# A change to a kernel

A Trainium2 kernel in raw Bass. Each change is traced through the code before it is run; then its result is given, and at the end why.

## The inputs

From the reference program:

~~~python
D_MODEL = 1024
BATCH = 1
SEQ = 256
DEPTH = 1
CHUNK = 64
CONV_CH = D_MODEL
CONV_K = 31
D_INNER = 2 * D_MODEL
HEAD_DIM = 64
N_HEADS = D_INNER // HEAD_DIM
N_GROUPS = 8
HEADS_PER_GROUP = N_HEADS // N_GROUPS
D_STATE = 128
SSM_CONV_K = 4
XBC_CH = D_INNER + 2 * N_GROUPS * D_STATE
FFN_HIDDEN = ((8 * D_MODEL // 3 + 255) // 256) * 256
RMS_EPS = 1e-6
LN_EPS = 1e-5
OFF_Z = 2 * CONV_CH
OFF_XBC = OFF_Z + D_INNER
OFF_DT = OFF_XBC + XBC_CH
OFF_GATE = OFF_DT + N_HEADS
IN_COLS = OFF_GATE + 2 * D_MODEL
LRU_HEADS = 16
LRU_HEAD_DIM = 64
D_LRU = LRU_HEADS * LRU_HEAD_DIM
SC_GROUPS = 8
SC_GROUP_DIM = 64
D_SC = SC_GROUPS * SC_GROUP_DIM
D_MIX = D_LRU + D_SC
D_IN = 2 * D_LRU + 3 * D_SC
LRU_CONV_WIDTH = 4
SC_CONV_WIDTH = 3
RG_C = 8.0
D_FF = 3 * D_MODEL
FFN_CONV_WIDTH = 3
EPS = 1e-6
_drawn_inputs = setup_inputs
def setup_inputs(seed=0):
    out = dict(first_inputs(seed))
    for name, value in second_inputs(seed + 1).items():
        if name != "x":
            out[name + "_2"] = value
    return out
def setup_inputs(seed=0):
    import zlib
    import numpy as np
    out = dict(_drawn_inputs(seed))
    spreads = {}
    factors = {'gate_b': 8.0,
     'glu_b': 4.783,
     'conv_ln_b': 5.726,
     'conv_pw_b': 3.452,
     'ssm_conv_b': 2.689,
     'norm1_g_2': 5.926,
     'lru_conv_b_2': 27.568,
     'lru_ba_2': 64.0,
     'lru_bx_2': 64.0,
     'norm2_g_2': 46.376,
     'final_g_2': 7.493}
    for name, (base, spread) in spreads.items():
        noise = np.random.default_rng([zlib.crc32(name.encode()), seed]).standard_normal(out[name].shape)
        drawn = base * np.exp(spread * noise) if base else spread * noise
        out[name] = jnp.asarray(drawn.astype(out[name].dtype))
    for name, factor in factors.items():
        out[name] = (out[name] * factor).astype(out[name].dtype)
    return out
~~~

## The kernel

This version passes the check below. Parts that the changes do not touch are left out, as marked.

~~~python
from contextlib import ExitStack
import numpy as np
import concourse.bass as bass
from concourse import mybir
F32 = mybir.dt.float32
F32R = mybir.dt.float32r
ALU = mybir.AluOpType
ACT = mybir.ActivationFunctionType
P = 128
T = 256
D = 1024
KD = D // P
TT = T // P
PIECE = 8 * P
RING = 8
# ... lines 16 to 23 left out
HPG = HEADS // GROUPS
HD = 64
D_INNER = 2 * D
SSM_K = 4
FFN = 2816
KF = FFN // P
# ... lines 30 to 32 left out
LRU_K = 4
# ... lines 34 to 36 left out
FFN_K = 3
# ... lines 38 to 52 left out
UP1 = MIX0 + KD
DOWN1 = UP1 + 2 * KF
LRUX0 = DOWN1 + KF
# ... lines 56 to 62 left out
NATIVE = frozenset(GLU_NATIVE) | frozenset([LOOP0 + 8 * i + n for i in range(GROUPS - 1) for n in OUT_AT]) | frozenset(range(TAIL0, PW0))
LOW_AT = (1, 4, 7)
LOW = [LOOP0 + 8 * i + n for i in range(GROUPS - 1) for n in LOW_AT if LOOP0 + 8 * i + n < GATES0 + LEAD]
# ... lines 66 to 71 stand in the diff
          ("ffn_pre_g", KD), ("ffn_post_g", KD), ("norm1_g_2", KD), ("lru_conv_w_2", KD * LRU_K),
          ("lru_conv_b_2", KD), ("lru_ba_2", KD), ("lru_bx_2", KD), ("lru_lambda_2", KD),
          ("sc_conv_w_2", KSC * SC_K), ("norm2_g_2", KD), ("ffn_conv_w_2", 2 * KF2 * FFN_K),
# ... lines 75 to 103 left out
def split_order(p, turn=0):
    return sum(q not in NATIVE and q not in LOW for q in range(p)) + 1 + (6 - len(LOW_AT) if p < GATES0 else 8) * turn
# ... lines 106 to 110 left out
        self.sem, self.n, self.turn = sem, 0, None
    def value(self):
        return self.n if self.turn is None else self.n + self.per * self.turn
    def up(self, instruction):
        instruction.then_inc(self.sem, 1)
        self.n += 1
        return self.value()
# ... lines 118 to 122 left out
def hybrid_kernel(nc, x_in, weights, params_in, w_dt, lru_w, consts, out):
    cs_dram = nc.dram_tensor("cs_dram", [HEADS + HPG, T], F32).ap()
    stack = ExitStack()
    with stack:
        def sb(name, shape, dt=F32, scope=stack):
            return scope.enter_context(nc.sbuf_tensor(name, shape, dt))
        def sem(name):
            return stack.enter_context(nc.semaphore(name))
        raw = sb("raw", [P, RING, PIECE])
        w_hi = sb("w_hi", [P, RING, PIECE], F32R)
        w_lo = sb("w_lo", [P, RING, PIECE], F32R)
        x = sb("x", [P, KD, T])
        h = sb("h", [P, KD, 2 * T], F32R)
        h_lo, h_hi = h[:, :, 0:T], h[:, :, T:2 * T]
        par = sb("par", [P, NPAR])
# ... lines 138 to 147 stand in the diff
        ident = cst[:, 0:P]
        ones = cst[:, P:2 * P]
        mask = cst[:, 2 * P:5 * P]
        s1 = ExitStack()
        v = sb("v", [P, KD, PAD + T], scope=s1)
        acc = sb("acc", [P, KD, T], scope=s1)
        s1.close()
        s2 = ExitStack()
# ... lines 156 to 160 left out
        m_wide = sb("m_wide", [P, KD, T])
# ... lines 162 to 181 left out
        s3.close()
        s4 = ExitStack()
# ... lines 184 to 189 stand in the diff
        a_t = sb("a_t", [P, KD, T], scope=s5)
        th = sb("th", [P, KD, T], scope=s5)
# ... lines 192 to 194 left out
        sc_sum = sb("sc_sum", [P, T], scope=s5)
        u2 = sb("u2", [P, 2, LRU_K - 1 + T], scope=s5)
        bias_x = sb("bias_x", [P, KD], scope=s5)
        s5.close()
# ... lines 199 to 206 left out
        rs, rs2 = mean[:, :], sq_sum[:, 1, :]
        A = [stack.enter_context(nc.psum_tensor(f"A{i}", [P, 512], F32)) for i in range(4)]
        B = stack.enter_context(nc.psum_tensor("B", [P, 4, 512], F32))
        sums = A[3][:, 0:TT]
        rstd = A[3][:, T:2 * T]
# ... lines 212 to 225 left out
        UP1_BANKS = [A[n][:, 0:T] for n in range(4)] + [B[:, n, 0:T] for n in (1, 2, 0, 3)]
        UP2_BANKS = [B[:, n, 0:T] for n in range(3)] + [A[0][:, 0:T], B[:, 3, 0:T]] + [A[n][:, 0:T] for n in (1, 2, 3)]
        weighted_hi, weighted_lo = hid_hi[:, 2 * KD:3 * KD, :], hid_lo[:, 2 * KD:3 * KD, :]
        early_up = m_wide[:, 0:4, :]
        UP1_WIDE = [A[n][:, :] for n in range(4)] + [B[:, n, :] for n in (1, 2, 0, 3)]
        up1_sums, up1_rstd = B[:, 3, 0:TT], B[:, 3, T:2 * T]
        DVE_OUT = 6
        pool_rstd = B[:, 2, T:2 * T]
        DOWN_BANKS = [B[:, n, :] for n in (1, 2, 0, 3)] + [A[n][:, :] for n in range(4)]
        down_sums, down_rstd = B[:, 1, 0:TT], B[:, 1, T:2 * T]
# ... lines 236 to 241 stand in the diff
            return A[2][:, (c % 2) * T:(c % 2 + 1) * T]
        def sc_bank(n):
# ... lines 244 to 250 left out
        hi_ready, lo_ready, pieces_done = sem("hi_ready"), sem("lo_ready"), sem("pieces_done")
# ... lines 252 to 255 left out
        mean_ready, scale_ready, rstd_ready = sem("mean_ready"), sem("scale_ready"), sem("rstd_ready")
        staged, stage_hi, operand_ready = sem("staged"), sem("stage_hi"), sem("operand_ready")
        act_steps, dve_steps, pool_steps = sem("act_steps"), sem("dve_steps"), sem("pool_steps")
        dt_raw_ready, dt_raw_used, cs_ready, tok_psum, scale_read = (
            sem("dt_raw_ready"), sem("dt_raw_used"), sem("cs_ready"), sem("tok_psum"), sem("scale_read"))
        gates_ready, rs_ready, rs2_ready, scaled = sem("gates_ready"), sem("rs_ready"), sem("rs2_ready"), sem("scaled")
# ... lines 262 to 270 left out
        m_copied = sem("m_copied")
# ... lines 272 to 275 left out
        copied, xp_ready, bd_ready, bd_drained, a_ready, m2_ready, mult_ready, gelu_ready = (
            sem("copied"), sem("xp_ready"), sem("bd_ready"), sem("bd_drained"), sem("a_ready"), sem("m2_ready"),
# ... lines 278 to 283 left out
        half_copied, up_half = sem("half_copied"), sem("up_half")
        output_done = sem("output_done")
# ... lines 286 to 291 stand in the diff
            return par[:, bass.ds(c + AT[name], 1)]
        block = stack.enter_context(nc.Block())
        @block.sync
        def _(sp_):
# ... lines 296 to 298 left out
            def load_first_piece(half_w, landed):
                at = slice(half_w * PIECE // 2, (half_w + 1) * PIECE // 2)
                sp_.dma_start(raw[:, 0, at], weights[0, :, 0, at]).then_inc(landed, 16)
# ... lines 302 to 308 left out
            for p, src in enumerate(stream_order()):
# ... lines 310 to 313 left out
                if p >= RING:
                    if p - RING in NATIVE:
                        sp_.wait_ge(pieces_done, p - RING + 1)
                    elif p - RING in LOW:
                        sp_.wait_ge(low_added[(p - RING - LOOP0) % RING], 16 * low_turn(p - RING))
                    else:
                        sp_.wait_ge(lo_ready, split_order(p - RING))
# ... lines 321 to 325 left out
            for c in range(0, DVE_OUT, 2):
                sp_.wait_ge(out_ready, c // 2 + 1)
                sp_.dma_start(out[:, c:c + 2, :], m_wide[:, c:c + 2, :]).then_inc(stored, 16)
            sp_.wait_ge(stored, 16 * (DVE_OUT // 2 + KD - DVE_OUT))
        @block.gpsimd
        def _(pool):
# ... lines 332 to 337 left out
            def rsqrt(n):
                pool.wait_ge(mean_ready, n)
                nc.gpsimd.tensor_tensor(scale[:, :], moment[:, :], half[:, :], ALU.pow).then_inc(scale_ready, 1)
# ... lines 341 to 366 left out
        def _(pe):
            mm = nc.tensor.matmul
            def tile(slot, j, hi, lo, dst, first, last, free=False):
                wh = w_hi[:, slot, j * P:(j + 1) * P]
                wl = w_lo[:, slot, j * P:(j + 1) * P]
                mm(dst, wh, lo, start=first, stop=False, skip_group_check=free)
                mm(dst, wh, hi, start=False, stop=False, skip_group_check=free)
                return mm(dst, wl, hi, start=False, stop=last, skip_group_check=free)
            def native_loaded(p, turn=0):
                pe.wait_ge(loaded[p % RING], 16 * (p // RING + 1) + 16 * turn)
            def native_piece(p, dst, operand, ready=None):
# ... lines 378 to 382 left out
                ins.then_inc(pieces_done, 1)
            def chunk_piece(p, turn, dst, hi, lo, operand=None):
                if p in LOW:
                    pe.wait_ge(low_added[(p - LOOP0) % RING], 16 * low_turn(p) + 16 * turn)
                else:
                    pe.wait_ge(lo_ready, split_order(p, turn))
# ... lines 389 to 392 left out
                ins.then_inc(pieces_done, 1)
            def wide_piece(p, turn, bank):
                pe.wait_ge(lo_ready, split_order(p, turn))
                for k in range(KD):
                    mm(bank, w_hi[:, p % RING, k * P:(k + 1) * P], h[:, k, :], start=k == 0, stop=False,
                       skip_group_check=True)
                    ins = mm(bank[:, 0:T], w_lo[:, p % RING, k * P:(k + 1) * P], h_hi[:, k, :], start=False,
                             stop=k == KD - 1, skip_group_check=True)
                ins.then_inc(pieces_done, 1)
# ... lines 402 to 404 left out
            def two_pieces(p, bank0, bank1, hi, lo, ready, n):
                pe.wait_ge(lo_ready, split_order(p + 1))
                for k in range(KD):
                    pe.wait_ge(ready, n + k + 1)
                    for j, bank in enumerate((bank0, bank1)):
                        ins = tile((p + j) % RING, k, hi[:, k, :], lo[:, k, :], bank, k == 0, k == KD - 1)
                        if k == KD - 1:
                            ins.then_inc(pieces_done, 1)
            def residual_sums(summed_n, squares_n, norm_bank):
                pe.wait_ge(squares_summed, summed_n)
                for t in range(TT):
                    mm(norm_bank[:, t:t + 1], sq_sum[:, 0, t * P:(t + 1) * P], ones[:, 0:1], start=t == 0, stop=False,
                       skip_group_check=True)
                pe.wait_ge(squares_ready, squares_n + KD)
                for t in range(TT):
                    ins = mm(norm_bank[:, t:t + 1], sq_wide[:, KD - 1, t * P:(t + 1) * P], ones[:, 0:1], start=False,
                             stop=True, skip_group_check=True)
                ins.then_inc(sums_ready, 1)
            def spread_residual(summed_n, norm_n, squares_n, bank, after=8, norm_bank=A[3]):
                residual_sums(summed_n, squares_n, norm_bank)
# ... lines 425 to 441 stand in the diff
                chunk_piece(p + 4, 0, banks[4], h_hi, h_lo)
                spread_scale(norm_n, norm_bank)
                chunk_piece(p + 5, 0, banks[5], h_hi, h_lo)
            def summed_squares(n, bank=A[3]):
                pe.wait_ge(squares_summed, n)
                for t in range(TT):
                    ins = mm(bank[:, t:t + 1], sq_sum[:, 0, t * P:(t + 1) * P], ones[:, 0:1], start=True, stop=True)
                ins.then_inc(sums_ready, 1)
            def spread_scale(n, bank=A[3]):
                pe.wait_ge(scale_ready, n)
                for t in range(TT):
                    ins = nc.tensor.transpose(bank[:, T + t * P:T + (t + 1) * P], scale[:, t:t + 1].to_broadcast([P, P]), ident)
                ins.then_inc(rstd_ready, 1)
            def stay_clocked(bank, n):
                for _ in range(n):
                    mm(bank, zero[:, :], zero[:, :].unsqueeze(1).to_broadcast([P, 4, P]), start=True, stop=True,
                       skip_group_check=True)
# ... lines 459 to 467 left out
            ins.then_inc(pieces_done, 1)
# ... lines 469 to 477 left out
            ins.then_inc(pieces_done, 1)
# ... lines 479 to 483 left out
            for c in range(1, KD):
                for j in range(2):
                    if c >= 2:
                        pe.wait_ge(pairs_drained, c - 1)
                    p, dst = GLU0 + 2 * c + j, A[2 * (c % 2) + j][:, 0:T]
# ... lines 489 to 532 left out
            def y_products(g):
                pe.wait_ge(m_ready, g + 1)
                for r in range(HPG):
                    rows = slice(HD * (r % 2), HD * (r % 2) + HD)
                    at = (r // 2) * T
# ... lines 538 to 549 left out
            def out_piece(p, turn, g, c, between=None):
                native_loaded(p, turn)
                pe.wait_ge(scale_read, g + 2)
                for m in range(KD):
                    if between is not None and m == KD // 2:
                        y_transposes(between)
                    ins = mm(acc_out(m), raw[:, p % RING, m * P:(m + 1) * P], yn[:, c, :], start=False, stop=False,
                             skip_group_check=True)
                ins.then_inc(pieces_done, 1)
# ... lines 559 to 599 left out
            two_pieces(MIX0, ring_bank(72), ring_bank(73), h_hi, h_lo, operand_ready, KD)
            for m in range(2, KD):
                if m < 3:
                    pe.wait_ge(mix_drained, KD - 2 + m)
# ... lines 604 to 610 stand in the diff
            chunk_piece(UP1 + 7, 0, UP1_BANKS[7], h_hi, h_lo)
            def ring_pair(j, turn):
                pe.wait_ge(staged, turn * 4 + (STAGED_FFN1 + j - 3))
                for half_ in range(2):
                    wide_piece(UP1 + 2 * j + half_, turn, UP1_WIDE[2 * (j % 4) + half_])
# ... lines 616 to 618 left out
            for j in range(UP1_TURNS * 4, KF):
                ring_pair(j, 0)
            def down_tile(slot, j, k, m, first, last):
# ... lines 622 to 625 left out
                return mm(DOWN_BANKS[m][:, 0:T], w_lo[:, slot, j * P:(j + 1) * P], hid_hi[:, k, :], start=False, stop=last,
                          skip_group_check=True)
            def down_turns(p, turns, operand, drained_by_now, drained_n):
                for n in range(turns * KD):
                    i, m = n // KD, n % KD
                    pe.wait_ge(lo_ready, split_order(p + n))
# ... lines 632 to 637 left out
                    ins.then_inc(pieces_done, 1)
            done1 = 3 * KD
            down_turns(DOWN1, 2, done1, staged, STAGED_FFN1 + KF - 3)
            for n in range(DOWN1_REST * KD):
                p = DOWN1 + 2 * KD + n // 8
                m, k = n // DOWN1_REST, n % DOWN1_REST
                if n % 8 == 0:
                    pe.wait_ge(lo_ready, split_order(p))
                if m == 0:
                    pe.wait_ge(operand_ready, done1 + 2 * KD + k + 1)
                ins = down_tile(p % RING, n % 8, 2 * KD + k, m, False, k == DOWN1_REST - 1)
                if n % 8 == 7:
# ... lines 650 to 656 stand in the diff
                if c == 0:
                    pe.wait_ge(lru_w_loaded, 48)
                    pe.wait_ge(copied, 3)
# ... lines 660 to 673 left out
            for n in range(3 * KSC):
                if n < 6:
                    pe.wait_ge(copied, n + 3 if n else 1)
# ... lines 677 to 682 left out
            for c in range(KD):
# ... lines 684 to 687 left out
                elif c >= 4:
                    pe.wait_ge(scaled, KF + c - 3)
                chunk_piece(LRUG0 + c, 0, GATE_BANKS[c % 4], h_hi, h_lo)
            ops += KD
            for n in range(KSC * KD):
                p = OUT2 + n // 8
                m, k = n // KSC, n % KSC
                if n % 8 == 0:
                    pe.wait_ge(lo_ready, split_order(p))
# ... lines 697 to 699 left out
                if n % 8 == 7:
                    ins.then_inc(pieces_done, 1)
            for m in range(KD):
                p = OUT2 + KSC + m
                pe.wait_ge(lo_ready, split_order(p))
# ... lines 705 to 751 left out
        def _(act):
# ... lines 753 to 815 left out
            def load_csrow(g):
                at = slice(g * HPG, (g + 1) * HPG) if isinstance(g, int) else bass.ds(g * HPG, HPG)
# ... lines 818 to 827 left out
            def first_taps(g, js=range(4)):
                act.wait_ge(drained, drained_by(g, 3))
                dyn = not isinstance(g, int)
                for j in js:
                    at = (g * 4 + j) * SSM_K + SSM_K - 1
# ... lines 833 to 897 left out
            def first_turn():
# ... lines 899 to 901 left out
                for n in range(6 + EARLY):
# ... lines 903 to 909 left out
                    if n in TURN_GATE:
                        drain_gate(TURN_GATE.index(n), n, p)
                    else:
                        drain_input(TURN_IN.index(n), n, p, 0)
# ... lines 914 to 927 left out
            def conv_operand(c):
                act.wait_ge(conv_norm, c + 1)
                F(acc[:, c, :], acc[:, c, :], ACT.Silu, bias=col("conv_ln_b", c)).then_inc(conv_operand_ready, 1)
                act.wait_ge(conv_operand_ready, c + 1)
                F(conv_hi[:, c, :], acc[:, c, :], ACT.Copy).then_inc(conv_high, 1)
            for n in range(2 * KD - EARLY):
                p = GATES0 + GATE_AT[n]
                drain_gate(EARLY + n, EARLY + n, p, ACT.Sigmoid if EARLY + n >= KD else ACT.Identity)
# ... lines 936 to 952 left out
            def mixed_high(m):
                act.wait_ge(mixed_ready, m + 1)
                F(h_hi[:, m, :], mixed[:, m, :], ACT.Copy).then_inc(stage_hi, 1)
# ... lines 956 to 959 left out
            mixed_high(KD - 2)
            mixed_high(KD - 1)
# ... lines 962 to 971 stand in the diff
                        split_hi(p + LEAD)
                    act.wait_ge(x_new, n + c + 1)
# ... lines 974 to 976 left out
            def scaled_operand(n, gain, norm_n, scale_of_token, ahead):
                for c in range(KD):
                    act.wait_ge(x_new, n + c + 1)
                    F(h_hi[:, c, :], x[:, c, :], ACT.Identity, scale=col(gain, c)).then_inc(stage_hi, 1)
                    F(sq_wide[:, c, 0:T], x[:, c, :], ACT.Square).then_inc(squares_ready, 1)
                for p in ahead:
                    split_hi(p)
                act.wait_ge(rstd_ready, norm_n)
                F(rs, scale_of_token, ACT.Copy).then_inc(rs_ready, 1)
            scaled_operand(0, "ffn_pre_g", 12, up1_rstd, range(UP1 + LEAD, UP1 + UP_LEAD))
            def ffn_pair(p, turn, n, dst):
                act.wait_ge(scaled, n - (STAGED_FFN1 - 1))
                F(stage2[:, (p // 2) % 2, :], stage2[:, (p // 2) % 2, :], ACT.Silu).then_inc(gate_ready, 1)
                split_hi(p + 1 + UP_LEAD, turn)
                act.wait_ge(staged, n + 1)
                F(dst, stage[:, (p // 2) % 2, :], ACT.Copy).then_inc(stage_hi, 1)
            def ffn_wide_pair(j, i, n, dst):
                p = UP1 + 2 * j
                for half_ in range(2):
                    act.wait_ge(pieces_done, p + half_ + 1 + 8 * i)
                    F(stage3[:, half_, :], UP1_WIDE[2 * (j % 4) + half_][:, T:2 * T],
                      ACT.Copy).then_inc(up_half, 1)
                    if 2 * j + half_ + UP_LEAD < 2 * KF + 8:
                        split_hi(p + half_ + UP_LEAD, i)
                    if half_ == 0:
                        act.wait_ge(scaled, n - (STAGED_FFN1 - 1))
                        F(stage2[:, j % 2, :], stage2[:, j % 2, :], ACT.Silu).then_inc(gate_ready, 1)
                act.wait_ge(staged, n + 1)
                F(dst, stage[:, j % 2, :], ACT.Copy).then_inc(stage_hi, 1)
            split_hi(UP1 + UP_LEAD)
            for j in range(4):
                ffn_pair(UP1 + 2 * j, 0, staged_n + j, hid_hi[:, j, :])
                if j < 3:
                    split_hi(UP1 + 2 * j + 2 + UP_LEAD)
# ... lines 1011 to 1014 left out
            for j in range(4 * UP1_TURNS, KF):
                ffn_wide_pair(j, 0, staged_n + j, hid_hi[:, j, :])
            staged_n += KF
# ... lines 1018 to 1023 stand in the diff
            for m in range(KD):
                if m == 0:
                    split_rest_hi(0)
                if ends_piece(m):
                    act.wait_ge(pieces_done, down1_done(m))
                else:
                    act.wait_ge(output_done, outputs_ended(m))
                if m == KD - 1:
                    copy_and_square(DOWN_BANKS[m][:, 0:T], m_wide[:, m, :], sq_wide[:, m, 0:T])
                else:
                    F(m_wide[:, m, :], DOWN_BANKS[m][:, T:2 * T], ACT.Copy).then_inc(half_copied, 1)
                    if m:
# ... lines 1036 to 1041 stand in the diff
            act.dma_start(bias_x[HD:P, :], params_in[0:HD, at]).then_inc(lru_w_loaded, 16)
            scaled_operand(KD, "norm1_g_2", 14, rstd, range(LRUX0 + LEAD, LRUX0 + LRU_LEAD))
            def lru_first_tap(c):
                act.wait_ge(copied, c + 1)
                F(xp[:, c, 0:T], u2[:, c % 2, LRU_K - 1:], ACT.Identity, scale=col("lru_conv_w_2", c * LRU_K + LRU_K - 1),
                  bias=col("lru_conv_b_2", c)).then_inc(lru_tap, 1)
            def lru_gates(c):
                act.wait_ge(bd_ready, c // 2 + 1)
                own.up(F(rg[:, c, :], gate_bank(c), ACT.Sigmoid, bias=col("lru_ba_2", c)))
# ... lines 1051 to 1073 left out
            F(th[:, :, :], th[:, :, :], ACT.Sqrt, scale=-1.0).then_inc(mult_ready, 1)
            for c in range(KD):
                act.wait_ge(scaled, KF + c + 1)
                F(stage2[:, c % 2, :], stage2[:, c % 2, :], ACT.Gelu_apprx_tanh).then_inc(gelu_ready, 1)
                if 1 <= c <= KSC:
                    act.wait_ge(sc_free, 1)
                    F(sc_hi[:, c - 1, :], sc[:, c - 1, :], ACT.Copy).then_inc(sc_high, 1)
                if c < LEAD:
                    split_hi(OUT2 + c)
            act.wait_ge(pieces_done, OUT2)
            for c in range(KD):
                act.wait_ge(lru_ready, c + 1)
                F(h_hi[:, c, :], lru[:, c, :], ACT.Copy).then_inc(stage_hi, 1)
            for c in range(KD):
# ... lines 1088 to 1091 left out
                F(weighted_hi[:, c, :], x[:, c, :], ACT.Identity, scale=col("norm2_g_2", c)).then_inc(stage_hi, 1)
# ... lines 1093 to 1099 left out
            def hid2_high(n, b):
                act.wait_ge(staged, n + (staged_n + 1))
                at = slice(n, n + 1) if isinstance(n, int) else bass.ds(n, 1)
# ... lines 1103 to 1106 left out
            def ffn2_pair(j, i, first=False, early=False):
# ... lines 1108 to 1110 left out
                for half_ in range(2):
# ... lines 1112 to 1117 left out
                    at = n * (2 * FFN_K) + (half_ * FFN_K + 2)
# ... lines 1119 to 1148 left out
        def _(dve):
            V = nc.vector
            own = Count(dve_steps)
            def after(value):
                dve.wait_ge(dve_steps, value)
# ... lines 1154 to 1165 left out
            def taps(c, ks, bias=None, start=None):
# ... lines 1167 to 1173 left out
                parts = (part[:, 0], part[:, 1])
                last = [None, None] if start else [own.value()] * 2
                for n, k in enumerate(ks):
                    dst = parts[n % 2]
# ... lines 1178 to 1303 left out
            def conv_inputs(g, js):
                dyn = not isinstance(g, int)
                def w(j, k):
                    at = (g * 4 + j) * SSM_K + k
# ... lines 1308 to 1464 left out
            for c in range(KD):
                V.tensor_tensor(acc[:, c, :], acc[:, c, :], mean[:, :], ALU.subtract).then_inc(centred, 1)
# ... lines 1467 to 1470 left out
            dve.wait_ge(rstd_ready, 10)
            for c in range(KD + 2):
# ... lines 1473 to 1475 left out
                if c >= 2:
                    dve.wait_ge(conv_high, c - 1)
                    V.tensor_tensor(conv_lo[:, c - 2, :], acc[:, c - 2, :], conv_hi[:, c - 2, :].bitcast(F32),
                                    ALU.subtract).then_inc(conv_low, 1)
            split_lo(PW0 + 5)
            dve.wait_ge(pieces_done, PW0)
# ... lines 1482 to 1485 left out
            for m in range(KD + 2):
                if m < KD:
                    dve.wait_ge(pieces_done, PW0 + m + 1)
# ... lines 1489 to 1491 left out
                    V.scalar_tensor_tensor(stage2[:, m % 2, :], A[(64 + m) % 3][:, 0:T], col("conv_pw_b", m),
                                           gates[:, m, :], ALU.add, ALU.mult).then_inc(mix_drained, 1)
                if 1 <= m <= KD:
                    after(own.value() - (m < KD))
                    dve.wait_ge(mix_drained, m)
                    V.tensor_tensor(mixed[:, m - 1, :], stage[:, (m - 1) % 2, :], stage2[:, (m - 1) % 2, :],
                                    ALU.add).then_inc(mixed_ready, 1)
                if m < KD:
                    split_lo(PW0 + m + LEAD)
# ... lines 1501 to 1506 stand in the diff
                last = []
                for c in range(KD + 2):
                    if c < KD:
                        dve.wait_ge(m_copied, copied_n + c + 1)
                        last.append(own.up(V.scalar_tensor_tensor(m_wide[:, c, :], m_wide[:, c, :], col(gain, c),
                                                                  rstd, ALU.mult, ALU.mult)))
                    for k in (0,) if c == 0 else range(max(c - 1, 1), min(c, KD)):
                        after(last[k])
                        V.tensor_tensor(x[:, k, :], x[:, k, :], m_wide[:, k, :], ALU.add).then_inc(x_new, 1)
                    if c >= 2:
                        dve.wait_ge(stage_hi, hi_n + c - 1)
                        V.scalar_tensor_tensor(h_lo[:, c - 2, :], x[:, c - 2, :], col(next_gain, c - 2),
                                               h_hi[:, c - 2, :].bitcast(F32), ALU.mult,
                                               ALU.subtract).then_inc(operand_ready, 1)
            def normed_operand(norm_n, gain, hi_n):
                dve.wait_ge(rstd_ready, norm_n)
                for k in range(KD + 2):
                    if k >= 2:
                        operand_low(hi_n + k - 2, staging(k - 2), h_hi[:, k - 2, :], h_lo[:, k - 2, :])
                    if k < KD:
                        if k >= 4:
                            dve.wait_ge(operand_ready, hi_n + k - 3)
                        V.scalar_tensor_tensor(staging(k), x[:, k, :], col(gain, k), rstd, ALU.mult,
                                               ALU.mult).then_inc(staged, 1)
            for c in range(KD):
# ... lines 1532 to 1540 stand in the diff
            moment_of(13, D, RMS_EPS, up1_sums).then_inc(mean_ready, 1)
            hi_n += KD
            def lru_rates():
# ... lines 1544 to 1547 left out
                n = own.up(V.tensor_scalar(sp[:, 2, :], col("lru_lambda_2", 0, KD), -1.0, 0.0, ALU.mult, ALU.max))
                after(n)
                n = own.up(V.tensor_tensor(sp[:, 3, :], sp[:, 2, :], sp[:, 6, :], ALU.add))
                after(n)
                V.tensor_scalar(sp[:, 7, :], sp[:, 3, :], -RG_C, None, ALU.mult).then_inc(c_ready, 1)
            def ffn_pair(p, turn, pair, hi, lo):
                b = (p // 2) % 2
# ... lines 1555 to 1561 stand in the diff
                n = own.up(V.tensor_tensor(stage[:, b, :], banks[1], rs, ALU.mult))
                after(n)
                dve.wait_ge(gate_ready, pair + (KD + 1))
                V.tensor_tensor(stage[:, b, :], stage2[:, b, :], stage[:, b, :], ALU.mult).then_inc(staged, 1)
                split_lo(p + 1 + UP_LEAD, turn)
                dve.wait_ge(stage_hi, pair + (hi_n + 1))
                V.tensor_tensor(lo, stage[:, b, :], hi.bitcast(F32), ALU.subtract).then_inc(operand_ready, 1)
            def ffn_wide_pair(j, turn, pair, hi, lo):
                p, b = UP1 + 2 * j, j % 2
                for half_ in range(2):
                    dve.wait_ge(up_half, pair * 2 + (half_ - 7))
                    whole = own.up(V.tensor_tensor(stage3[:, half_, :], UP1_WIDE[2 * (j % 4) + half_][:, 0:T],
                                                   stage3[:, half_, :], ALU.add))
                    if half_ == 0:
                        dve.wait_ge(staged, pair + (STAGED_FFN1 - 1))
                        after(whole)
                        V.tensor_tensor(stage2[:, b, :], stage3[:, 0, :], rs, ALU.mult).then_inc(scaled, 1)
                        split_lo(p + UP_LEAD, turn)
                    else:
                        dve.wait_ge(operand_ready, pair + (hi_n - 1))
# ... lines 1582 to 1584 left out
                dve.wait_ge(gate_ready, pair + (KD + 1))
                V.tensor_tensor(stage[:, b, :], stage2[:, b, :], stage[:, b, :], ALU.mult).then_inc(staged, 1)
                split_lo(p + 1 + UP_LEAD, turn)
                dve.wait_ge(stage_hi, pair + (hi_n + 1))
                V.tensor_tensor(lo, stage[:, b, :], hi.bitcast(F32), ALU.subtract).then_inc(operand_ready, 1)
# ... lines 1590 to 1592 left out
            with dve.Fori(1, UP1_TURNS) as i:
                own.enter(i - 1, 12)
                for j in range(4):
                    at = bass.ds(i * 4 + j, 1)
                    ffn_wide_pair(j, i, i * 4 + j, hid_hi[:, at, :].rearrange("p a t -> p (a t)"),
                                  hid_lo[:, at, :].rearrange("p a t -> p (a t)"))
                own.leave(UP1_TURNS - 1)
            for j in range(4 * UP1_TURNS, KF):
                ffn_wide_pair(j, 0, j, hid_hi[:, j, :], hid_lo[:, j, :])
            hi_n += KF
            staged_n += KF
            def split_rest_lo(c):
# ... lines 1605 to 1610 stand in the diff
                V.tensor_tensor(m_wide[:, c, :], m_wide[:, c, :], DOWN_BANKS[c][:, 0:T], ALU.add).then_inc(m_copied, 1)
                if c:
# ... lines 1613 to 1620 stand in the diff
            moment_of(15, D, RMS_EPS).then_inc(mean_ready, 1)
            for p in range(LRUX0 + LEAD + 2, LRUX0 + LRU_LEAD):
                split_lo(p)
            hi_n += KD
            after(own.up(V.memset(u2[:, :, 0:LRU_K - 1], 0.0)))
            dve.wait_ge(rs_ready, 2)
            def lru_input(c):
# ... lines 1628 to 1634 stand in the diff
                    if k:
                        after(n)
                    ins = V.scalar_tensor_tensor(xp[:, c, 0:T], u2[:, c % 2, k:k + T], col("lru_conv_w_2", c * LRU_K + k),
                                                 xp[:, c, 0:T], ALU.mult, ALU.add)
                    if k < LRU_K - 2:
# ... lines 1640 to 1655 left out
            for n_ in range(3 * KSC):
                k, j = n_ // 3, n_ % 3
                if j == 0:
                    dve.wait_ge(pieces_done, SC0 + n_ + 1)
                    if k >= 2:
                        dve.wait_ge(sc_ready, k - 1)
                    V.tensor_tensor(stage2[:, k % 2, :], sc_bank(n_), rs2, ALU.mult).then_inc(sc_copied, 1)
                if n_ >= 2:
                    split_lo(SC0 + n_ + LRU_LEAD - 2)
                if j == 1:
                    dve.wait_ge(sc_copied, k + 1)
                    dve.wait_ge(pieces_done, SC0 + n_ + 1)
# ... lines 1668 to 1762 left out
            def hid2_low(n, b):
                dve.wait_ge(stage_hi, n + (hi_n + 1))
                at = slice(n, n + 1) if isinstance(n, int) else bass.ds(n, 1)
# ... lines 1766 to 1768 left out
            def ffn2_pair(j, i, first=False, early=False):
# ... lines 1770 to 1773 left out
                for k, half_ in ((1, 0), (1, 1), (0, 0), (0, 1)):
# ... lines 1775 to 1779 left out
                    at = n * (2 * FFN_K) + (half_ * FFN_K + k)
# ... lines 1781 to 1898 left out
def kernel(**inputs):
# ... lines 1900 to 1902 left out
    at = 2 * D + D_INNER + 2 * D_INNER
# ... lines 1904 to 1926 left out
~~~

## The check

Each version is built for the chip and then run in the instruction-level simulator with its race detector on. The run must end, and the outputs must be finite and agree with the reference within bounds. A version can fail by a data race, a semaphore race, a deadlock, NaN or inf, wrong values, a read of memory that it has not written, or a refusal by the build. The simulator fills memory that was never written with NaN and refuses most reads of bytes that still belong to an earlier tile.

## Change 1, to the kernel above

~~~diff
--- before.py
+++ after.py
@@ -66,6 +66,7 @@
 UP1_TURNS = 2 * KF // RING
 UP2_TURNS = 2 * KF2 // RING
 DOWN1_REST = KF - 2 * KD
+APART = (1, 2, 3, 4, 5)
 PARAMS = [("mix_pre_g", KD), ("glu_b", 2 * KD), ("conv_dw_w", KD * CONV_K), ("conv_dw_b", KD),
           ("conv_ln_g", KD), ("conv_ln_b", KD), ("conv_pw_b", KD), ("ssm_conv_w", 32 * SSM_K),
           ("ssm_conv_b", 32), ("d_skip", 16), ("ssm_norm_g", 16), ("gate_b", 2 * KD), ("mix_post_g", KD),
@@ -138,10 +139,14 @@
         cst = sb("cst", [P, 5 * P])
         half = sb("half", [P, TT])
         zero = sb("zero", [P, P], F32R)
+        gains = sb("gains", [P, 2, KD])
         mean = sb("mean", [P, T])
         sq_sum = sb("sq_sum", [P, 2, T])
         moment = sb("moment", [P, TT])
         scale = sb("scale", [P, TT])
+        s0a = ExitStack()
+        m_stage = sb("m_stage", [P, 2 * T], F32R, s0a)
+        s0a.close()
         stage = sb("stage", [P, 2, T])
         stage2 = sb("stage2", [P, 2, T])
         sp = sb("sp", [P, 8, KD])
@@ -184,6 +189,7 @@
         hid = sb("hid", [P, KF2, 2 * T], F32R, s4)
         hid_lo, hid_hi = hid[:, :, 0:T], hid[:, :, T:2 * T]
         stage3 = sb("stage3", [P, 2, T], scope=s4)
+        m_apart = sb("m_apart", [P, len(APART) - 2, 2 * T], F32R, s4)
         s4.close()
         s5 = ExitStack()
         ig = sb("ig", [P, KD, T], scope=s5)
@@ -236,6 +242,11 @@
         LRU_BANKS = [A[n][:, 0:T] for n in range(3)] + [B[:, n, 0:T] for n in range(4)] + [A[3][:, 0:T]]
         SC_BANKS = [A[0][:, 0:T]] + [B[:, n, 0:T] for n in range(4)] + [A[3][:, 0:T]]
         GATE_BANKS = [A[n][:, 0:T] for n in (1, 2, 0, 3)]
+        mix_x = {k: hid[:, KD + k, :] for k in APART}
+        mix_m = {k: hid[:, 2 * KD + k, :] for k in APART}
+        down_x = {k: h[:, k, :] for k in APART}
+        down_m = {k: m_apart[:, i - 2, :] if i > 1 else m_stage[:, :] if i else hid[:, KF, :] for i, k in enumerate(APART)}
+        mix_apart, down_apart = B[:, 0, 0:T], B[:, 3, 0:T]
         def gate_bank(c):
             return A[1][:, (c % 2) * T:(c % 2 + 1) * T]
         def input_bank(c):
@@ -286,6 +297,9 @@
         early_scaled = sem("early_scaled")
         weighted, pool_out = sem("weighted"), sem("pool_out")
         last_scale = sem("last_scale")
+        gains_ready, x_high, x_low, m_high, m_low = (
+            sem("gains_ready"), sem("x_high"), sem("x_low"), sem("m_high"), sem("m_low"))
+        m_products, m_scaled, apart_added = sem("m_products"), sem("m_scaled"), sem("apart_added")
         def col(name, c, n=1):
             return par[:, AT[name] + c:AT[name] + c + n]
         def dcol(name, c):
@@ -425,17 +439,33 @@
                 stay_clocked(bank, 4)
                 spread_scale(norm_n, norm_bank)
                 stay_clocked(bank, after)
+            def apart_residual(p, n, bank, evacuated, summed_n, norm_n, squares_n, norm_bank, xs, ms, apart):
+                pe.wait_ge(lo_ready, split_order(p))
+                pe.wait_ge(x_low, n * len(APART))
+                pe.wait_ge(m_copied, evacuated)
+                for i, k in enumerate(APART):
+                    if i == 2:
+                        residual_sums(summed_n, squares_n, norm_bank)
+                    tile(p % RING, k, xs[k][:, T:], xs[k][:, 0:T], bank, i == 0, False, True)
+                spread_scale(norm_n, norm_bank)
+                pe.wait_ge(m_low, n * len(APART))
+                for k in APART:
+                    ins = tile(p % RING, k, ms[k][:, T:], ms[k][:, 0:T], apart, k == APART[0], k == APART[-1], True)
+                ins.then_inc(m_products, 1)
             def scaled_four(p, operand, summed_n, norm_n, banks, norm_bank):
                 pe.wait_ge(lo_ready, split_order(p + 3))
                 for k in range(KD):
                     at = slice(k * P, (k + 1) * P)
                     pe.wait_ge(stage_hi, operand + k + 1)
-                    for j in range(4):
-                        mm(banks[j], w_hi[:, (p + j) % RING, at], h_hi[:, k, :], start=k == 0, stop=False)
-                        mm(banks[j], w_lo[:, (p + j) % RING, at], h_hi[:, k, :], start=False, stop=False)
+                    for j in range(k in APART, 4):
+                        mm(banks[j], w_hi[:, (p + j) % RING, at], h_hi[:, k, :], start=k == 0 and j > 0, stop=False,
+                           skip_group_check=True)
+                        mm(banks[j], w_lo[:, (p + j) % RING, at], h_hi[:, k, :], start=False, stop=False,
+                           skip_group_check=True)
                     pe.wait_ge(operand_ready, operand + k + 1)
-                    for j in range(4):
-                        ins = mm(banks[j], w_hi[:, (p + j) % RING, at], h_lo[:, k, :], start=False, stop=k == KD - 1)
+                    for j in range(k in APART, 4):
+                        ins = mm(banks[j], w_hi[:, (p + j) % RING, at], h_lo[:, k, :], start=False, stop=k == KD - 1,
+                                 skip_group_check=True)
                         if k == KD - 1:
                             ins.then_inc(pieces_done, 1)
                 summed_squares(summed_n, norm_bank)
@@ -604,7 +634,7 @@
                 else:
                     pe.wait_ge(m_copied, m - 2)
                 chunk_piece(MIX0 + m, 0, ring_bank(72 + m), h_hi, h_lo)
-            spread_residual(3, 11, 2 * KD, B[:, 0, :], norm_bank=B[:, 3, :])
+            apart_residual(UP1, 1, UP1_BANKS[0], KD - 1, 3, 11, 2 * KD, B[:, 3, :], mix_x, mix_m, mix_apart)
             scaled_four(UP1, 2 * KD, 4, 12, UP1_BANKS, B[:, 3, :])
             chunk_piece(UP1 + 6, 0, UP1_BANKS[6], h_hi, h_lo)
             pe.wait_ge(rs_ready, 1)
@@ -650,7 +680,7 @@
                     ins.then_inc(pieces_done, 1)
                 elif k == DOWN1_REST - 1:
                     ins.then_inc(output_done, 1)
-            spread_residual(5, 13, 4 * KD, B[:, 2, :], norm_bank=B[:, 1, :])
+            apart_residual(LRUX0, 2, LRU_BANKS[0], KD + 5, 5, 13, 4 * KD, B[:, 1, :], down_x, down_m, down_apart)
             ops = done1 + KF
             def block_gates(c):
                 pe.wait_ge(xp_ready, c + 2)
@@ -962,10 +992,20 @@
             def copy_and_square(src, dst_copy, dst_square):
                 F(dst_square, src, ACT.Square).then_inc(squares_ready, 1)
                 F(dst_copy, src, ACT.Copy).then_inc(m_copied, 1)
+            def x_part(k, gain, parts):
+                F(parts[k][:, T:], x[:, k, :], ACT.Identity, scale=col(gain, k)).then_inc(x_high, 1)
+            def m_part(k, n, parts):
+                act.wait_ge(gains_ready, n + 1)
+                act.wait_ge(m_copied, n * KD + k + 1)
+                F(parts[k][:, T:], m_wide[:, k, :], ACT.Identity, scale=gains[:, n, k:k + 1]).then_inc(m_high, 1)
             for m in range(KD):
                 split_hi(MIX0 + m + LEAD)
+                if m < len(APART):
+                    x_part(APART[m], "ffn_pre_g", mix_x)
                 act.wait_ge(pieces_done, MIX0 + m + 1)
                 copy_and_square(A[(72 + m) % 3][:, 0:T], m_wide[:, m, :], sq_wide[:, m, 0:T])
+                if m in APART:
+                    m_part(m, 0, mix_m)
             def residual_squares(n, first=0, end=0):
                 for c in range(KD):
                     for p in splits_before(c, out2_done, first, end - 1):
@@ -1018,6 +1058,9 @@
             n = own.up(F(sp[:, 0, :], col("lru_lambda_2", 0, KD), ACT.Abs))
             act.wait_ge(act_steps, n)
             F(sp[:, 1, :], sp[:, 0, :], ACT.Exp, scale=-1.0).then_inc(sp_exp, 1)
+            act.wait_ge(pieces_done, DOWN1)
+            for k in APART:
+                x_part(k, "norm1_g_2", down_x)
             def split_rest_hi(m):
                 for p in splits_before(m, down1_done, DOWN1 + UP_LEAD - LEAD, LRUX0):
                     split_hi(p + LEAD)
@@ -1036,6 +1079,8 @@
                         split_rest_hi(m)
                     act.wait_ge(m_copied, KD + m + 1)
                     F(sq_wide[:, m, 0:T], m_wide[:, m, :], ACT.Square).then_inc(squares_ready, 1)
+                    if m in APART:
+                        m_part(m, 1, down_m)
             act.dma_start(bd[:, :, :, :], lru_w).then_inc(lru_w_loaded, 16)
             at = slice(AT["lru_bx_2"], AT["lru_bx_2"] + KD)
             act.dma_start(bias_x[0:HD, :], params_in[HD:P, at]).then_inc(lru_w_loaded, 16)
@@ -1501,6 +1546,24 @@
                 if m >= 2:
                     operand_low(hi_n + m - 2, mixed[:, m - 2, :], h_hi[:, m - 2, :], h_lo[:, m - 2, :])
             hi_n += KD
+            def x_part_low(k, i, n, gain, parts):
+                dve.wait_ge(x_high, n * len(APART) + i + 1)
+                V.scalar_tensor_tensor(parts[k][:, 0:T], x[:, k, :], col(gain, k), parts[k][:, T:].bitcast(F32),
+                                       ALU.mult, ALU.subtract).then_inc(x_low, 1)
+            def m_part_low(k, n, parts):
+                dve.wait_ge(m_high, n * len(APART) + APART.index(k) + 1)
+                V.scalar_tensor_tensor(parts[k][:, 0:T], m_wide[:, k, :], gains[:, n, k:k + 1],
+                                       parts[k][:, T:].bitcast(F32), ALU.mult, ALU.subtract).then_inc(m_low, 1)
+            def m_products_scaled(n, dst, rstd, apart):
+                dve.wait_ge(m_products, n)
+                after(own.up(V.tensor_copy(dst, rstd)))
+                V.tensor_tensor(dst, apart, dst, ALU.mult).then_inc(m_scaled, 1)
+            def add_apart(n, dst, bank):
+                dve.wait_ge(m_scaled, n)
+                V.tensor_tensor(dst, bank, dst, ALU.add).then_inc(apart_added, 1)
+                dve.wait_ge(apart_added, n)
+            V.tensor_tensor(gains[:, 0, :], col("mix_post_g", 0, KD), col("ffn_pre_g", 0, KD), ALU.mult).then_inc(gains_ready, 1)
+            V.tensor_tensor(gains[:, 1, :], col("ffn_post_g", 0, KD), col("norm1_g_2", 0, KD), ALU.mult).then_inc(gains_ready, 1)
             def residual_scaled(sums_n, norm_n, gain, next_gain, hi_n, copied_n, sums, rstd):
                 moment_of(sums_n, D, RMS_EPS, sums).then_inc(mean_ready, 1)
                 dve.wait_ge(rstd_ready, norm_n)
@@ -1532,9 +1595,14 @@
                 split_lo(MIX0 + c + LEAD)
                 if c < KD - 2:
                     add_square(sq_wide, 2 * KD, c)
+                if c < len(APART):
+                    x_part_low(APART[c], c, 0, "ffn_pre_g", mix_x)
                 if c == KD - 2:
                     add_next_to_last(sq_wide, 2 * KD)
+                if c - 1 in APART:
+                    m_part_low(c - 1, 0, mix_m)
             residual_scaled(12, 11, "mix_post_g", "ffn_pre_g", hi_n, 0, up1_sums, up1_rstd)
+            m_products_scaled(1, stage3[:, 0, :], up1_rstd, mix_apart)
             sum_squares(sq_wide, 3 * KD)
             for p in range(UP1 + LEAD, UP1 + UP_LEAD):
                 split_lo(p)
@@ -1555,7 +1623,9 @@
                 banks = UP1_BANKS[(p - UP1) % 8:(p - UP1) % 8 + 2]
                 dve.wait_ge(pieces_done, p + 1 + 8 * turn)
                 dve.wait_ge(staged, pair + (STAGED_FFN1 - 1))
-                V.tensor_tensor(stage2[:, b, :], banks[0], rs, ALU.mult).then_inc(scaled, 1)
+                if pair == 0:
+                    add_apart(1, stage3[:, 0, :], banks[0])
+                V.tensor_tensor(stage2[:, b, :], stage3[:, 0, :] if pair == 0 else banks[0], rs, ALU.mult).then_inc(scaled, 1)
                 split_lo(p + UP_LEAD, turn)
                 dve.wait_ge(pieces_done, p + 2 + 8 * turn)
                 dve.wait_ge(operand_ready, pair + (hi_n - 1))
@@ -1605,6 +1675,8 @@
                 for p in splits_before(c, down1_done, DOWN1 + UP_LEAD - LEAD, LRUX0):
                     split_lo(p + LEAD)
             split_rest_lo(0)
+            for i, k in enumerate(APART):
+                x_part_low(k, i, 1, "norm1_g_2", down_x)
             lru_rates()
             for c in range(KD - 1):
                 dve.wait_ge(half_copied, c + 1)
@@ -1613,8 +1685,11 @@
                     add_square(sq_wide, 4 * KD, c - 1)
                 if c:
                     split_rest_lo(c)
+                if c - 1 in APART:
+                    m_part_low(c - 1, 1, down_m)
             add_next_to_last(sq_wide, 4 * KD)
             residual_scaled(14, 13, "ffn_post_g", "norm1_g_2", hi_n, KD, down_sums, down_rstd)
+            m_products_scaled(2, sc_sum[:, :], down_rstd, down_apart)
             sum_squares(sq_wide, 5 * KD)
             for p in range(LRUX0 + LEAD, LRUX0 + LEAD + 2):
                 split_lo(p)
@@ -1628,7 +1703,10 @@
                 dve.wait_ge(pieces_done, LRUX0 + c + 1)
                 if c >= 2:
                     dve.wait_ge(xp_ready, c - 1)
-                V.tensor_tensor(u2[:, c % 2, LRU_K - 1:], LRU_BANKS[c], rs, ALU.mult).then_inc(copied, 1)
+                if c == 0:
+                    add_apart(2, sc_sum[:, :], LRU_BANKS[0])
+                V.tensor_tensor(u2[:, c % 2, LRU_K - 1:], LRU_BANKS[c] if c else sc_sum[:, :], rs,
+                                ALU.mult).then_inc(copied, 1)
             def lru_conv(c):
                 dve.wait_ge(lru_tap, c + 1)
                 for k in range(LRU_K - 1):
~~~

### Trace

1. Hunks in order.
 - `APART = (1,2,3,4,5)`.
 - New SBUF: `gains` (64 B per partition), `m_stage` (2048 B, scope closed before `stage`), `m_apart` (6 KiB at the end of scope s4).
 - Views: `mix_x` is hid 9..13, `mix_m` hid 17..21, `down_x` h 1..5, `down_m` {1: hid 22, 2: m_stage, 3..5: m_apart}. Banks: `mix_apart` B0, `down_apart` B3.
 - Eight semaphores.
 - PE: `apart_residual` replaces both printed `spread_residual` calls; `scaled_four` skips j=0 for k in APART.
 - ACT: `x_part`, `m_part`. DVE: `x_part_low`, `m_part_low`, `m_products_scaled`, `add_apart`, two `gains` products.
 - First bank of UP1 and of LRUX now goes through stage3[0] or sc_sum.

2. Algebra. The new x is x + m·post·rstd, and the operand is that times the next gain. For k=1..5 piece 0 becomes W·(x·next) in the bank plus rstd·W·(m·post·next). `gains[:, 0]` is mix_post·ffn_pre and `gains[:, 1]` is ffn_post·norm1_2, matching the gains given to `residual_scaled`. `add_apart` sums the two before `rs`. Chunks k=0,6,7 come from `scaled_four`, whose `range(k in APART, 4)` starts at 0 for them. Each chunk is counted once.

3. Accumulation bits. The x tiles open A0 with `i == 0`, so `first_mm` clears that bank once. `residual_sums` at i=2 goes to B3 (mix) or B1 (down), other banks. In `scaled_four`, `start=k == 0 and j > 0` leaves j=0 accumulating; banks 1..3 still start at k=0. The apart group opens its own bank at k=1 and stops at k=5. No second start lands in A0 before the drain.

4. Is A0 free? Mix: `ring_bank(72+m)` gives A0 for m=0,3,6; `evacuated` = 7 is the `m_copied` of m=6. The square of that bank precedes the copy on ACT, a strict FIFO. Down: DOWN_BANKS[4] is A0; DVE's add for c=4 makes m_copied 8+5=13, and KD+5=13. ACT's own increment is for m=7, after it waited for KD+m+1=15 at m=6, so it cannot stand in for the thirteenth. B3, used for c=3, is free at 12.

5. Can B0 be overwritten before DVE reads it? UP1_BANKS[6] is B0, written by `chunk_piece(UP1 + 6...)`. Before that PE passes `summed_squares(4)`, which waits for `squares_summed`. DVE calls `sum_squares(sq_wide, 3 * KD)` after `m_products_scaled(1, ...)`, and that read precedes it in DVE's FIFO. The copy of `up1_rstd` from B3 precedes it likewise, so the new sums in B3 are safe. For down, B3 is LRU_BANKS[6] and B1 LRU_BANKS[4]; `sum_squares(5 * KD)` also follows `m_products_scaled(2, ...)`. The LRU call of `scaled_four` is left out; its shape is taken from the helper.

6. Semaphore counts. x_high: ACT makes 5 in the mix loop (m=0..4) and 5 before down; DVE waits for n·5+i+1, so 1..5 and 6..10. m_high runs in order m=1..5; DVE waits for index+1 at c=2..6, inside range(8) and range(7). PE waits x_low and m_low at 5 and 10. gains_ready reaches 2 before any n=1 use. m_products, m_scaled and apart_added go 1, 2. Each has a single producing engine.

7. Deadlock? At DVE c=0, x_high 1 is given by ACT m=0 after only `split_hi` and an x read. At c=2, m_high 1 needs ACT m=1 past pieces_done MIX0+2, whose low split DVE did earlier. At down, DVE runs `split_rest_lo(0)` and then waits for x_high 6; ACT gives it once pieces_done reaches DOWN1, before its own `split_rest_hi(0)`. UP1 completion needs nothing later from DVE. In apart_residual PE waits for the split of LRUX0; both engines split the remaining pieces before `residual_scaled`. No cycle shows.

8. Same-engine reads. `m_products_scaled` waits on the copy with `after(own.up(...))`; `add_apart` waits for m_scaled, then apart_added, before the multiply reads. `m_part` waits for m_copied k+1 after ACT's own copy. `m_part_low` gets gains and m_wide ordered through m_high. Each dependent read has its wait.

9. Reuse of h at down. ACT writes h_hi after pieces_done DOWN1, so every UP1 read is over; DVE writes h_lo after x_high. The new operands overwrite h only after x_new, which follows rstd_ready 13, raised by the transposes PE issues after the x tiles. PE matmuls complete in order, so that closes.

10. `m_stage` lies over `stage`: `s0a.close()` frees 2048 B and stage takes 2·256·4 = 2048. Last old readers are ACT's copy and DVE's low subtraction for pairs 20 and 21; m_part(2) needs m_copied 11, which DVE raises after those. Later stage writes on DVE come after m_products 2. The bytes are ordered.

11. hid 9..13 and 17..21 in the mix phase: FFN1 writes them only after pair 0, behind m_products. Could an s3 buffer still be read there? ACT's x_part at m=0 waits only for mixed_ready, while DVE may still read `mixed[:, 6]` and `mixed[:, 7]`. The scopes of mixed are in lines left out, so overlap with hid 9 is not shown. From m=1 on, pieces_done MIX0+1 covers it.

12. m_apart and hid 22 against s5. s4 holds hid 48 KiB, stage3 2 KiB, m_apart at 50..56 KiB. s5 begins at the same base with 24 KiB of ig, a_t, th, then lines 192 to 194 left out, then sc_sum, u2, bias_x. The `bias_x` DMAs (and `bd`) are issued by ACT after its m loop, without waiting for m_products 2, while PE may read m_apart. bias_x overlaps only if the unseen lines take about 23 to 29 KiB. That cannot be settled. sc_sum, the other s5 write, follows the m_products wait; u2's memset follows in DVE order.

13. stage3[0] as destination: ACT's next write to it is in a wide pair, after `scaled` 1, the multiply that reads it. For sc_sum, c=0 consumes it before the SC work.

14. Legality. Each vector instruction has at most one PSUM tensor: apart with dst, bank with dst. F32R outputs and bitcast inputs have the shapes of the existing h_hi and h_lo operations; GpSimd gains nothing. Growth is small.

15. Weighing. No printed line shows a fault; counts, banks and algebra agree. The riskiest new access is DVE's late read of B0 and B3, closed by `sum_squares` standing after `m_products_scaled`. The doubt left is the unseen placement of bias_x, bd and mixed, which would be a data race. A pass is forecast.

Verdict before the run: it passes the check (chance of passing: 68 in 100).

### Result

The version passed the check. It also gave the right result on a Trainium2 chip.

## Why change 1 passed

A near version failed with a data race:

~~~text
PsumBankConflict: PSUM bank conflict (core 0): DVE READ(B) and the earlier Activation READ(B) both use PSUM bank 7, partitions 0-31, and nothing orders them: the earlier instruction is Activation instruction #466 and engine DVE is only synchronized with Activation instructions through #464.
Prior Instruction I-6355 : ACT Activation wait:S[rstd_ready]>=11 out=[dt.float32@mean_set:[[256, 128], [1, 256]]] in=[dt.float32@B_set+1792:[[2048, 128], [1, 256]], 0, 1, 0] func=ActivationFunctionType.Copy  update:S[m_scale]++1
[cut]
~~~

From that version to this one (the hunks that bear on the fault; 6 others are left out):

~~~diff
--- before.py
+++ after.py
@@ -297,5 +300,5 @@
         gains_ready, x_high, x_low, m_high, m_low = (
             sem("gains_ready"), sem("x_high"), sem("x_low"), sem("m_high"), sem("m_low"))
-        m_scale, m_products, m_scaled, apart_added = sem("m_scale"), sem("m_products"), sem("m_scaled"), sem("apart_added")
+        m_products, m_scaled, apart_added = sem("m_products"), sem("m_scaled"), sem("apart_added")
         def col(name, c, n=1):
             return par[:, AT[name] + c:AT[name] + c + n]
@@ -1021,8 +1024,4 @@
                 act.wait_ge(rstd_ready, norm_n)
                 F(rs, scale_of_token, ACT.Copy).then_inc(rs_ready, 1)
-            def copy_scale(norm_n, scale_of_token):
-                act.wait_ge(rstd_ready, norm_n)
-                F(rs, scale_of_token, ACT.Copy).then_inc(m_scale, 1)
-            copy_scale(11, up1_rstd)
             scaled_operand(0, "ffn_pre_g", 12, up1_rstd, range(UP1 + LEAD, UP1 + UP_LEAD))
             def ffn_pair(p, turn, n, dst):
@@ -1087,5 +1086,4 @@
             act.dma_start(bias_x[0:HD, :], params_in[HD:P, at]).then_inc(lru_w_loaded, 16)
             act.dma_start(bias_x[HD:P, :], params_in[0:HD, at]).then_inc(lru_w_loaded, 16)
-            copy_scale(13, down_rstd)
             scaled_operand(KD, "norm1_g_2", 14, rstd, range(LRUX0 + LEAD, LRUX0 + LRU_LEAD))
             def lru_first_tap(c):
@@ -1557,8 +1555,8 @@
                 V.scalar_tensor_tensor(parts[k][:, 0:T], m_wide[:, k, :], gains[:, n, k:k + 1],
                                        parts[k][:, T:].bitcast(F32), ALU.mult, ALU.subtract).then_inc(m_low, 1)
-            def m_products_scaled(n, dst):
+            def m_products_scaled(n, dst, rstd, apart):
                 dve.wait_ge(m_products, n)
-                dve.wait_ge(m_scale, n)
-                V.tensor_tensor(dst, apart_bank, rs, ALU.mult).then_inc(m_scaled, 1)
+                after(own.up(V.tensor_copy(dst, rstd)))
+                V.tensor_tensor(dst, apart, dst, ALU.mult).then_inc(m_scaled, 1)
             def add_apart(n, dst, bank):
                 dve.wait_ge(m_scaled, n)
@@ -1605,5 +1603,5 @@
                     m_part_low(c - 1, 0, mix_m)
             residual_scaled(12, 11, "mix_post_g", "ffn_pre_g", hi_n, 0, up1_sums, up1_rstd)
-            m_products_scaled(1, stage3[:, 0, :])
+            m_products_scaled(1, stage3[:, 0, :], up1_rstd, mix_apart)
             sum_squares(sq_wide, 3 * KD)
             for p in range(UP1 + LEAD, UP1 + UP_LEAD):
@@ -1692,5 +1690,5 @@
             add_next_to_last(sq_wide, 4 * KD)
             residual_scaled(14, 13, "ffn_post_g", "norm1_g_2", hi_n, KD, down_sums, down_rstd)
-            m_products_scaled(2, sc_sum[:, :])
+            m_products_scaled(2, sc_sum[:, :], down_rstd, down_apart)
             sum_squares(sq_wide, 5 * KD)
             for p in range(LRUX0 + LEAD, LRUX0 + LEAD + 2):
~~~

The easiest place to break is bank B3 just after the scale is spread. In the mix phase `up1_rstd` is `B[:, 3, T:2 * T]`, and DVE reads it as soon as `rstd_ready` reaches 11.

The near version also ran `copy_scale(11, up1_rstd)` on ACT behind the same `rstd_ready` wait. The message names that pair: `I-6355`, ACT's Copy at `B_set+1792` (3·512+256, so bank 3 of B, PSUM bank 7), and a DVE read of B synchronized only through Activation #464. The near version's DVE wait on `m_scale` came too late, after `residual_scaled` had already read the bank.

Here `V.tensor_copy(dst, rstd)` makes the copy on DVE itself, so both reads share one queue. ACT's remaining read, `F(rs, scale_of_token, ACT.Copy)`, waits for `rstd_ready` 12. PE raises that after `summed_squares(4)`, whose `squares_summed` comes from `sum_squares(sq_wide, 3 * KD)`, issued after DVE's copy.

The deciding rule is the PSUM page's: two engines may not touch one bank and quadrant at once, reads against reads included. The matching `copy_scale(13, down_rstd)` is likely the same fault in B1; not run.

The trace in hindsight. Step 5 comes nearest to the deciding point: it placed `m_products_scaled` before `sum_squares`, which holds back PE's next writes to B0 and B3. The near version has that same order and failed, so the order alone did not decide it. Step 5 never named a read of `up1_rstd` by ACT, the engine that collided in the near version, though the same line orders the one that remains. Recounted and agreeing: `m_copied` 7 and 13, `x_high` 1..5 and 6..10, hid 9..13 and 17..21, 2048 bytes for `m_stage`. Step 12's range of 23 to 29 KiB holds for `m_apart`, but its "only if" leaves out `hid` 22, at 44 to 46 KiB, which `bias_x` would overlap if the unseen lines took about 17 to 19 KiB. Steps 11 and 12 left doubts resting on left-out lines, the placement of `mixed`, `bd` and `bias_x`; the pass shows no race there. Step 5's view of the LRU call was a guess from the helper's shape.

To carry over. When a change adds a read of a PSUM bank, list every other engine that reads that bank after the same semaphore value, since two reads also collide, and find the wait that separates them.
